# A change to a kernel

A Trainium2 kernel in raw Bass. Each change is traced through the code before it is run; then its result is given, and at the end why.

## The inputs

From the reference program:

~~~python
D_MODEL = 1024
BATCH = 1
SEQ = 256
DEPTH = 2
CHUNK = 64
PLE_DIM = 256
N_A = DEPTH // 2
N_B = DEPTH - N_A
POOL_WINDOWS = (2, 4, 8, 16)
N_POOL_GROUPS = len(POOL_WINDOWS)
POOL_GROUP_DIM = D_MODEL // N_POOL_GROUPS
POOL_WMAX = max(POOL_WINDOWS)
SB_HEADS = 16
SB_HEAD_DIM = D_MODEL // SB_HEADS
SB_SCALE = SB_HEAD_DIM ** -0.5
Q_BLOCK = 128
EPS = 1e-6
MLA_HEADS = 8
MLA_NOPE = 64
MLA_ROPE = 32
MLA_V = 64
MLA_QK = MLA_NOPE + MLA_ROPE
MLA_Q_RANK = 256
MLA_KV_RANK = 128
ROPE_THETA = 10000.0
MOBA_HEADS = 8
MOBA_HEAD_DIM = 64
MOBA_W = MOBA_HEADS * MOBA_HEAD_DIM
MOBA_BLOCK = 256
MOBA_TOPK = 3
MOBA_Q_CHUNK = 16
S5_GROUP = 16
S5_GROUPS = D_MODEL // S5_GROUP
S5_STATE = 64
S5_CHUNK = 128
DT_MIN = 1e-3
DT_MAX = 1e-1
D_FF = 4 * D_MODEL
N_EVEN = (DEPTH + 1) // 2
N_ODD = DEPTH // 2
IN_SIZES = [MLA_Q_RANK, MLA_KV_RANK, MLA_ROPE, MOBA_W, MOBA_W, MOBA_W]
IN_COLS = sum(IN_SIZES)
IN_SPLITS = [int(v) for v in np.cumsum(IN_SIZES)[:-1]]
def setup_inputs(seed=0):
    out = dict(first_inputs(seed))
    for name, value in second_inputs(seed + 1).items():
        if name != "x":
            out[name + "_2"] = value
    return out
def setup_inputs(seed=0):
    import zlib
    import numpy as np
    out = dict(_drawn_inputs(seed))
    spreads = {}
    factors = {'a_norm': 2.715,
     'a_scale': 3.822,
     'kv_norm': 5.144,
     'k_norm': 8.0,
     'b_norm': 5.034,
     'b_q_norm': 8.0,
     'mix_norm_g_2': 6.69,
     'g_cq_2': 8.0,
     'g_ckv_2': 8.0,
     'g_qn_mla_2': 8.0,
     'g_kn_mla_2': 8.0,
     'g_qn_moba_2': 8.0,
     'g_kn_moba_2': 8.0,
     'lam_re_2': 64.0,
     'lam_im_2': 34.816,
     'log_dt_2': 39.88,
     'b_re_2': 46.808,
     'b_im_2': 50.288,
     'c_re_2': 48.664,
     'c_im_2': 51.8,
     'ffn_norm_g_2': 8.0}
    for name, (base, spread) in spreads.items():
        noise = np.random.default_rng([zlib.crc32(name.encode()), seed]).standard_normal(out[name].shape)
        drawn = base * np.exp(spread * noise) if base else spread * noise
        out[name] = __import__('jax').numpy.asarray(drawn.astype(out[name].dtype))
    for name, factor in factors.items():
        out[name] = (out[name] * factor).astype(out[name].dtype)
    return out
~~~

## The kernel

This version passes the check below. Parts that the changes do not touch are left out, as marked.

~~~python
from contextlib import ExitStack
import concourse.bass as bass
from concourse import mybir
F32 = mybir.dt.float32
BF16 = mybir.dt.bfloat16
F32R = mybir.dt.float32r
ALU = mybir.AluOpType
ACT = mybir.ActivationFunctionType
AX_X = mybir.AxisListType.X
P = 128
S, D = 256, 1024
NT = S // P
# ... lines 13 to 20 left out
MH, MQK, MNOPE, MROPE = 8, 96, 64, 32
# ... lines 22 to 26 left out
FC = 8
NB = FC * 2 * 4 * GI
# ... lines 29 to 31 left out
FS = tuple(2 * QS[m % 4] + m // 4 for m in range(FC))
UG_BLOCKS = (0, 2, 1, 3)
AHEAD = 3
MOBA_TURNS = {4: ("qmoba", 0), 5: ("qmoba", 1), 6: ("kmoba", 0), 7: ("kmoba", 1)}
BIG = -1.0e30
LAG = 2
HID_BANKS = (2, 2)
# ... lines 39 to 45 stand in the diff
            "d_skip": 8, "g_cq": 2, "g_ckv": 1, "k_norm": 1, "q_norm": 1, "qn_mla": 1, "kn_mla": 1,
            "qn_moba": 1, "kn_moba": 1}
VEC_AT = {}
for _n, _k in VEC_ROWS.items():
    VEC_AT[_n] = sum(VEC_ROWS[m] for m in VEC_AT)
NVEC = sum(VEC_ROWS.values())
CONST_COLS = {"ident": 128, "tneg": 128, "skip_at": 128, "mask_st": 128, "mask_ts": 128, "cos": 32, "sin": 32,
# ... lines 53 to 58 left out
def constants():
# ... lines 60 to 64 left out
    put("ident", np.eye(P))
# ... lines 66 to 85 left out
class Units:
    def __init__(self):
        self.at, self.bank, self.before, self.by, self.count = {}, [], [], [], []
        self.last, self.turn, self.banks, self.high = {}, 0, list(range(8)), {}
    def add(self, name, freed_by, bank=None):
        if freed_by == "av":
            self.high[name] = len(self.high) + 1
            freed_by = "v"
        if bank is None:
            bank = self.banks[self.turn % len(self.banks)]
            self.turn += 1
        q = len(self.bank)
        assert name not in self.at, name
        self.at[name] = q
        self.bank.append(bank)
        self.before.append(self.last.get(bank))
        self.by.append(freed_by)
        self.count.append(self.by.count(freed_by))
        self.last[bank] = q
    def done(self, name):
        return self.at[name] + 1
    def emptied(self, name):
        return self.count[self.at[name]]
    def freed_in_order(self, names):
        counts = sorted(self.count[self.at[name]] for name in names)
        for name, count in zip(names, counts):
# ... lines 112 to 130 left out
def plan():
# ... lines 132 to 185 left out
    u.banks, u.turn = [4, 5, 6, 7], 0
    u.add(("rmap", 0), "v", bank=0)
    for b in range(5):
        if b < 4:
            u.add(("ug", b), "v", bank=4 + b)
        if b >= 2:
            u.add(("inject", b - 2), "v", bank=2 + b)
    u.add(("inject", 3), "v", bank=7)
# ... lines 194 to 199 stand in the diff
        u.add(("state_outT", b), "a")
    u.banks, u.turn = list(range(8)), 0
    for h in range(2):
        gemm(u, ("val", h), 1, "v")
        if h:
            turned_in_two(u, ("ffn", 1), (0, 1))
# ... lines 206 to 268 left out
    def add(name, parts, reader):
        out.append((name, parts, reader))
# ... lines 271 to 311 left out
def program(nc, w, out):
# ... lines 313 to 331 left out
    with ExitStack() as ctx:
        def sb(name, shape, dt=F32):
            return ctx.enter_context(nc.sbuf_tensor(name, shape, dt))
        def sem(name):
            return ctx.enter_context(nc.semaphore(name))
        ps = [ctx.enter_context(nc.psum_tensor(f"bank{i}", [P, 512], F32)) for i in range(8)]
        x = sb("x", [P, NT, D])
        h = sb("h", [P, NT, D])
        sp_hi = nc.alloc_sbuf_tensor_at("sp_hi", [P, 4, 384], F32R, offset=nc.sbuf_base)
        sp_lo = nc.alloc_sbuf_tensor_at("sp_lo", [P, 4, 384], F32R, offset=nc.sbuf_base + 4 * KC * S)
        hT = sb("hT", [P, 2, KC, S], F32R)
        hT_hi, hT_lo = hT[:, 0], hT[:, 1]
        ple_rows = nc.alloc_sbuf_tensor_at("ple_rows", [P, 2, D], F32, offset=nc.sbuf_base)
        xg_at = nc.alloc_sbuf_tensor_at("xg_at", [P, 8 * S], F32, offset=nc.sbuf_base)
        hidT_hi = sb("hidT_hi", [P, 4, S], F32R)
        hidT_lo = sb("hidT_lo", [P, 4, S], F32R)
        work = sb("work", [P, 12288])
        aux = sb("aux", [P, 5504])
        ring = sb("ring", [P, RING, BLK])
        split_at = nc.sbuf_base
        whi = sb("whi", [P, PARTS, BLK // 2], F32R)
        wlo = sb("wlo", [P, PARTS, BLK // 2], F32R)
        spare = nc.alloc_sbuf_tensor_at("spare", [P, 2, PARTS, BLK // 2], F32, offset=split_at)
        sig = sb("sig", [P, 2, 512])
        pT = sb("pT", [P, 2, 2, S])
        tneg_r = nc.alloc_sbuf_tensor_at("tneg_r", [P, P], F32R, offset=nc.sbuf_base)
        vrows = sb("vrows", [NVEC, P])
        vcols = sb("vcols", [P, NVEC])
        cst = sb("cst", [P, NCONST])
        bf = sb("bf", [P, 3, P], BF16)
        allneg = sb("allneg", [P, P])
        inv = sb("inv", [P, 2, NT])
        half_neg = sb("half_neg", [P, 32])
        ssq = sb("ssq", [P, 6, NT])
        ms = sb("ms", [P, 6, NT])
        rstd = sb("rstd", [P, 6, NT])
        ssh = sb("ssh", [P, 32])
        msh = sb("msh", [P, 32])
        rsh = sb("rsh", [P, 32])
        lowss = sb("lowss", [P, 4])
        lowms = sb("lowms", [P, 4])
        lowr = sb("lowr", [P, 4])
        nmax = sb("nmax", [P, 2, MH, NT])
        den = sb("den", [P, 2, MH, NT])
        rden = sb("rden", [P, 2, MH, NT])
        pa = sb("pa", [P, 2 * GQ, L + 1])
# ... lines 378 to 383 stand in the diff
        fade8 = sb("fade8", [P, GQ])
        block_landed = [[sem(f"block_landed{i}{half}") for half in "ab"] for i in range(RING)]
        (pe_done, act_emptied, dve_emptied, tables_landed, p_landed, pools_landed, vecs_landed,
         masks_ready, gains_ready, x_updated, ssq_ready, ms_ready, rstd_ready, headms_ready, headr_ready,
         heads_normed, logs_ready, sp_ready, lowms_ready, lowr_ready, max_ready, f2_done, halves_ready,
         dt_ready, zr_ready, exp_ready, angle_ready, sin_ready, s5_landed, inputs_scaled,
         injects_made, readouts_made, zeros_ready, zeros_stored, x_chunked, rows_ready, skips_scaled, states_ready,
         regrouped, waves_turned, waves_ready, fades_ready, gelu_ready,
         act_step, dve_step, pool_step, out_stored) = (
            sem(n) for n in (
                "pe_done", "act_emptied", "dve_emptied", "tables_landed", "p_landed",
# ... lines 395 to 401 left out
        val_landed = [sem(f"val_landed{b}") for b in range(2)]
        toep_landed = [sem(f"toep_landed{s}") for s in range(4)]
        readout_stored, taps_stored = ([sem(f"{n}_stored{b}") for b in range(2)] for n in ("readout", "taps"))
        x_half_landed = [sem(f"x_half_landed{b}") for b in range(2)]
        piece_landed = [sem(f"piece_landed{kk}") for kk in range(4)]
        ident_landed, piece_high, piece_low = (sem(n) for n in ("ident_landed", "piece_high", "piece_low"))
        ple_landed, lam_landed = sem("ple_landed"), sem("lam_landed")
        high_made, low_made, high_turned, inv_ready, gelu_high, relu_ready, first_used, exps_ready = (
# ... lines 410 to 415 stand in the diff
        def half_of(g):
            name = split_names[g // 2]
            n = size[name] // 2
            return name, slice(n * (g % 2), n * (g % 2) + n), (slice(None), g % PARTS, slice(0, n))
        def raw_rows(g):
            name, cols, _ = half_of(g)
# ... lines 422 to 432 left out
        ident, tneg = const("ident"), const("tneg")
# ... lines 434 to 455 left out
        junk = xg_at[:, 0:1024]
# ... lines 457 to 464 left out
        prods = aux[:, 4864:5376].rearrange("p (n k c) -> p n k c", n=4, k=4)
        scaled = work[:, 4096:6144].rearrange("p (n f c) -> p n f c", n=4, f=FC)
        s5_gain = work[:, 10240:10752].rearrange("p (f c) -> p f c", f=FC)
        xch = aux[:, 1024:3072].rearrange("p (j n) -> p j n", j=L)
        xg = xg_at[:, :].rearrange("p (l i j) -> p l i j", l=16, j=L)
        ug = work[:, 2048:4096].rearrange("p (g c) -> p g c", g=G)
# ... lines 471 to 476 stand in the diff
        toep_slot = [(2 * order["val", 0] + part) % PARTS for part in range(2)]
        val_rows = work[:, 4096:8192].rearrange("p (b n) -> p b n", b=2)
        rmap = row_scales[:, 0:NC]
        rrow = row_scales[:, NC:2 * NC].rearrange("p (t c) -> p t c", t=NT)
        yc = work[:, 0:2048].rearrange("p (f j n) -> p f j n", f=2, j=L)
# ... lines 482 to 484 left out
        def _(sp):
            def toep_in(part, pairs=(0, 1)):
                if part == 0:
# ... lines 488 to 491 left out
                for b in range(2):
                    sp.wait_ge(taps_stored[b], 16 * (part + 1))
                for pair in pairs:
                    for s in range(4):
                        rows = bass.AP(tensor=w["scratch_taps"].tensor, ap=[[1024, GI], [64, L], [1, 512]],
                                       offset=((2 * part + pair) * P + 32 * s) * 1024 + 64)
                        if part or pair:
                            sp.wait_ge(toep_landed[s], 16 * (2 * part + pair))
                        sp.dma_start(spare[:, pair, toep_slot[part], 512 * s:512 * s + 512], rows)\
# ... lines 501 to 516 left out
            for n, (name, parts, _) in enumerate(blocks):
# ... lines 518 to 524 left out
                if name == ("readout", 1):
# ... lines 526 to 528 left out
                    for t in range(NT):
                        for nb in range(2):
                            sp.wait_ge(dve_emptied, u.emptied(("acc", 0, 2 * t + nb)))
# ... lines 532 to 563 left out
                if name[0] == "readout":
                    for b in range(2):
                        sp.wait_ge(readout_stored[b], 32 * (name[1] + 1))
                    for q, (at, src) in enumerate(parts):
# ... lines 568 to 572 left out
                        if name[1] and q == 1:
                            sp.wait_ge(pe_done, done(("inject", 3)))
# ... lines 575 to 587 left out
            for k, (t, c0, c1) in enumerate(OUT_PIECES):
                sp.wait_ge(dve_emptied, u.emptied(("acc", 1, k)))
# ... lines 590 to 592 left out
        def _(pe):
            def begin(name):
                before = u.before[u.at[name]]
                if before is not None and u.by[before] == "a":
                    pe.wait_ge(act_emptied, u.count[before])
                elif before is not None:
                    pe.wait_ge(dve_emptied, u.count[before])
                return bank(name)
            def emptied(name):
                if u.by[u.at[name]] == "a":
                    pe.wait_ge(act_emptied, u.emptied(name))
                else:
                    pe.wait_ge(dve_emptied, u.emptied(name))
# ... lines 606 to 672 left out
            pe.transpose(b[:, 0:NVEC], vrows[:, :], ident[0:NVEC, 0:NVEC]).then_inc(pe_done, 1)
# ... lines 674 to 745 left out
            def stick_logits(c):
                pair = [begin(("logits", 2 * c + odd)) for odd in range(2)]
# ... lines 748 to 837 left out
            def moba_scores(i):
                pair = [begin(("scores", i + odd)) for odd in range(2)]
# ... lines 840 to 1023 left out
            def tap_product(n):
                b = begin(("toep", n))
                part, half = n // 2, n % 2
                wt = [spare[:, pair, toep_slot[part], :].rearrange("p (s j m h o) -> p s j m h o", s=4, j=L, m=2, h=GH)
                      for pair in range(2)]
                for s in range(4):
                    for q in range(4):
                        rows = slice(32 * QS[q], 32 * QS[q] + 32)
                        last = pe.matmul(b[rows, s * P:(s + 1) * P].rearrange("p (j o) -> p j o", j=L),
                                         ug[:, GQ * half + 8 * QS[q] + 4 * part + s, :], wt[q // 2][:, s, :, q % 2, half, :],
                                         start=(s == 0), stop=False, skip_group_check=True)
                last.then_inc(pe_done, 1)
            def read_out(part, halves, quarters):
                wr = weights(("readout", part), 32, P)
                for s in range(4):
                    for r in range(2):
                        for half in halves:
                            rows = slice(GP * half, GP * half + GP)
                            for q in quarters:
                                to = slice(32 * QS[q], 32 * QS[q] + 32)
                                last = pe.matmul(bank(("state_out", 2 * part + half))[to, s * P:(s + 1) * P],
                                                 states[rows, 8 * (4 * part + q) + 4 * r + s, :], wr[rows, 8 * q + 4 * r + s, :],
                                                 start=False, stop=(r == 1), skip_group_check=True)
                            if s == 3 and r == 1 and q == 3:
                                last.then_inc(pe_done, 1)
            def state_turn(n):
                b = begin(("state_outT", n))
                half = n // 2
                for part in range(2):
                    emptied(("state_out", 2 * part + half))
# ... lines 1054 to 1061 stand in the diff
            for part in range(2):
                for s in range(4):
                    pe.wait_ge(toep_landed[s], 32 * (part + 1))
                for half in range(GH):
                    tap_product(2 * part + half)
# ... lines 1067 to 1077 stand in the diff
                    pe.wait_ge(states_ready, 3)
                    weights_here(("readout", 1))
                    read_out(1, (0, 1), (2, 3))
            for n in range(4):
                state_turn(n)
            for hh in range(2):
# ... lines 1084 to 1088 left out
        def _(act):
            steps_done = [0]
            def link(ins):
                steps_done[0] += 1
                ins.then_inc(act_step, 1)
                act.wait_ge(act_step, steps_done[0])
            def filled(name):
                act.wait_ge(pe_done, done(name))
                return bank(name)
            def copy_out(name, dst, src=None, scale=1.0, func=ACT.Copy):
                b = filled(name)
                act.activation(dst, b[:, :] if src is None else src, func, scale=scale).then_inc(act_emptied, 1)
            def turned_out(stage, pairs, units=(1, 3), width=P):
                for k in units:
                    b = filled(("T", stage, k))
                    for n, (dst, name, one) in enumerate(pairs):
                        if name is None:
                            ins = act.activation(dst[0:width, 2 * k:2 * k + 2, :].rearrange("p c s -> p (c s)"),
                                                 b[0:width, :], ACT.Copy)
                            continue
                        for cc in range(2):
                            c = 2 * k + cc
                            ins = act.activation(dst[0:width, c, :], b[0:width, cc * S:cc * S + S], ACT.Copy,
                                                 scale=gain(name, 0 if one else c, width))
                    ins.then_inc(act_emptied, 1)
            def turned_high(stage, name, units=range(4)):
                for k in units:
                    b = filled(("T", stage, k))
                    if name is None:
                        ins = act.activation(hT_hi[:, 2 * k:2 * k + 2, :].rearrange("p c s -> p (c s)"), b[:, :], ACT.Copy)
                    else:
                        for cc in range(2):
                            ins = act.activation(hT_hi[:, 2 * k + cc, :], b[:, cc * S:cc * S + S], ACT.Copy,
                                                 scale=gain(name, 2 * k + cc))
                    ins.then_inc(high_turned, 1)
            def fill(g):
# ... lines 1125 to 1138 left out
                if name[0] in gained:
                    for kk in range(4):
                        n = slice(512 * kk, 512 * kk + 512)
                        ins = act.activation(whi[at][:, n], ring[:, slot[name], cols][:, n], ACT.Copy,
                                             scale=gain(gained[name[0]], 4 * (g % 2) + kk))
                    ins.then_inc(high_made, 1)
# ... lines 1145 to 1166 left out
            act.wait_ge(dve_emptied, u.emptied("vec"))
# ... lines 1168 to 1350 left out
            def hidden_high(layer, n):
# ... lines 1352 to 1354 left out
                for k in range(2):
                    if HID_BANKS[layer] == 4:
                        act.wait_ge(hid_made, 2 * (FB * layer + n) + k + 1)
                    else:
                        act.wait_ge(dve_emptied, u.emptied((("f1", layer, n), 0, k)))
                    act.activation(to[:, 2 * k:2 * k + 2, :], hid[:, 2 * k:2 * k + 2, :], ACT.Copy).then_inc(hid_high, 1)
            def mlp(layer, m):
# ... lines 1362 to 1364 left out
                for i in range(FB + 1):
# ... lines 1366 to 1386 left out
                    if layer == 0 and i == 5:
                        act.preload_act_table_set("silu_and_others")
                        act.wait_ge(waves_turned, 1)
                        act.activation(waves[:, :, :], waves[:, :, :], ACT.Sin, scale=6.283185).then_inc(waves_ready, 1)
# ... lines 1391 to 1400 left out
            for t in range(NT):
                for nb in range(2):
                    act.wait_ge(dve_emptied, u.emptied(("acc", 0, 2 * t + nb)))
# ... lines 1404 to 1415 left out
            for n in (0, 1, 3):
# ... lines 1417 to 1419 left out
                part, half = n // 2, n % 2
# ... lines 1421 to 1459 left out
        def _(dve):
            steps_done = [0]
            def link(ins):
                steps_done[0] += 1
                ins.then_inc(dve_step, 1)
                dve.wait_ge(dve_step, steps_done[0])
            def filled(name):
                dve.wait_ge(pe_done, done(name))
                return bank(name)
            def emptied(name):
                dve.wait_ge(act_emptied, u.emptied(name))
            def turned_out(stage, pairs, units=(0, 2), width=P, chunks=8):
                for k in units:
                    b = filled(("T", stage, k))
                    for n, (dst, name, one) in enumerate(pairs):
                        if name is None:
                            ins = dve.tensor_copy(dst[0:width, 2 * k:2 * k + 2, :].rearrange("p c s -> p (c s)"),
                                                  b[0:width, :])
                            continue
                        for cc in range(min(2, chunks - 2 * k)):
                            c = 2 * k + cc
                            ins = dve.tensor_scalar(dst[0:width, c, :], b[0:width, cc * S:cc * S + S],
                                                    gain(name, 0 if one else c, width), None, ALU.mult)
                    ins.then_inc(dve_emptied, 1)
            def turned_low(stage, name, units=range(4)):
                for k in units:
                    b = bank(("T", stage, k))
                    dve.wait_ge(high_turned, u.high[("T", stage, k)])
                    for cc in range(2):
                        c = 2 * k + cc
                        ins = dve.scalar_tensor_tensor(out=hT_lo[:, c, :], in0=b[:, cc * S:cc * S + S],
                                                       scalar=1.0 if name is None else gain(name, c), in1=hT_hi[:, c, :],
                                                       op0=ALU.mult, op1=ALU.subtract)
                    ins.then_inc(dve_emptied, 1)
            def fill(g):
                name, cols, at = half_of(g)
                dve.wait_ge(high_made, g + 1)
                if name[0] in gained:
                    for kk in range(4):
                        n = slice(512 * kk, 512 * kk + 512)
                        ins = dve.scalar_tensor_tensor(out=wlo[at][:, n], in0=ring[:, slot[name], cols][:, n],
                                                       scalar=gain(gained[name[0]], 4 * (g % 2) + kk),
                                                       in1=whi[at][:, n], op0=ALU.mult, op1=ALU.subtract)
                    ins.then_inc(low_made, 1)
                    return
                dve.tensor_tensor(wlo[at], raw_rows(g), whi[at], ALU.subtract).then_inc(low_made, 1)
# ... lines 1506 to 1509 left out
            def refill_piece(name, half, kk):
# ... lines 1511 to 1514 left out
                ins = dve.tensor_tensor(wlo[at][:, n], raw_rows(g)[:, n], whi[at][:, n], ALU.subtract)
                if kk == 3:
                    ins.then_inc(low_made, 1)
# ... lines 1518 to 1524 left out
            def add_to_x(stage, nb_at, nb, t):
                b = filled((stage, nb, t))
                xs = x[:, t, nb_at * 512:(nb_at + 1) * 512]
                dve.tensor_tensor(xs, xs, b[:, :], ALU.add).then_inc(dve_emptied, 1)
            def s5_angles():
# ... lines 1530 to 1539 left out
                both, turns, o = lam[:, 10:12, :], lam[:, 12:14, :], lam[:, 6:8, :]
                link(dve.tensor_copy(lam[:, 11, :], lam[:, 4, :]))
                link(dve.tensor_scalar(turns, both, 1 / tau, magic, ALU.mult, ALU.add))
                link(dve.tensor_scalar(turns, turns, magic, None, ALU.subtract))
                link(dve.scalar_tensor_tensor(out=o, in0=turns, scalar=-c1, in1=both, op0=ALU.mult, op1=ALU.add))
# ... lines 1545 to 1550 left out
                link(dve.tensor_scalar(lam[:, 11, :], lam[:, 11, :], magic, None, ALU.subtract))
                link(dve.tensor_tensor(turn8[:, :], lam[:, 10, :], lam[:, 11, :], ALU.subtract))
            def waves_made(step):
                quarter, whole = (waves[:, n, :].rearrange("p (x c) -> p x c", c=NC) for n in range(2))
                if step == 0:
                    link(dve.tensor_tensor(whole, const("ramp").unsqueeze(1).broadcast_to([P, GQ, NC]),
                                           turn8[:, :].unsqueeze(2).broadcast_to([P, GQ, NC]), ALU.mult))
# ... lines 1558 to 1561 left out
                link(dve.tensor_scalar(fades, fades, 12582912.0, None, ALU.subtract))
                ins = dve.tensor_tensor(v, v, fades, ALU.subtract)
                if step == 1:
                    link(ins)
                else:
                    ins.then_inc(waves_turned, 1)
            def scaled_chunks(n):
                b = filled(("ug", n))
# ... lines 1570 to 1595 stand in the diff
                        one, two = (v[:, r, m].rearrange("p m (q c) -> p m q c", c=NC)[:, :, :, 0:NC - 1]
                                    for v in (spun, crossed))
                        to = states[:, 32 * pair:32 * pair + 32, :].rearrange("p (m r q) c -> p r m q c", m=4, r=2)[:, r, m, :, 1:NC]
                        ins = dve.tensor_tensor(to, one, two, op)
                    ins.then_inc(states_ready, 1)
                    dve.wait_ge(states_ready, (2 if m.start == 0 else 3) if pair else 1)
            def s5_powers():
# ... lines 1603 to 1627 left out
                link(dve.tensor_tensor(e2, e2, lam[:, 4, :], ALU.subtract))
                dve.tensor_tensor(lam[:, 6, :], c, b2, ALU.mult)
                dve.tensor_tensor(lam[:, 7, :], e2, b2, ALU.mult)
                for m in (1, 2, 4):
                    ar, ai = re[:, 0:m, :], im[:, 0:m, :]
                    br, bi = (v[:, m - 1:m, :].broadcast_to([P, m, GQ]) for v in (re, im))
                    for n, (p1, p2) in enumerate(((ar, br), (ai, bi), (ar, bi), (ai, br))):
                        ins = dve.tensor_tensor(prods[:, n, 0:m, :], p1, p2, ALU.mult)
                    link(ins)
                    dve.tensor_tensor(re[:, m:2 * m, :], prods[:, 0, 0:m, :], prods[:, 1, 0:m, :], ALU.subtract)
                    link(dve.tensor_tensor(im[:, m:2 * m, :], prods[:, 2, 0:m, :], prods[:, 3, 0:m, :], ALU.add))
            def s5_inputs():
# ... lines 1640 to 1648 left out
                both = bb[:, 0:NB].rearrange("p (f r q i) -> p f r q i", f=FC, r=2, q=4)
# ... lines 1650 to 1661 left out
                dve.tensor_tensor(halves[:, :, 0, :], scaled[:, 0], scaled[:, 1], ALU.subtract).then_inc(inputs_scaled, 1)
                dve.tensor_tensor(halves[:, :, 1, :], scaled[:, 2], scaled[:, 3], ALU.add).then_inc(inputs_scaled, 1)
            def s5_inject(f):
# ... lines 1665 to 1675 left out
                for r in range(2):
                    other = b[:, 4 - 4 * r:8 - 4 * r].unsqueeze(3).broadcast_to([P, 4, GI, L])
                    dve.tensor_tensor(at[:, 4 * r:4 * r + 4], ai[:, 4 * r:4 * r + 4], other, ALU.mult)
                link(dve.tensor_tensor(to, ar, b.unsqueeze(3).broadcast_to([P, 8, GI, L]), ALU.mult))
                dve.tensor_tensor(injects[f], injects[f], t2, ALU.add).then_inc(injects_made, 1)
            def s5_taps(f):
                for half in range(GH):
                    b = filled(("taps", f, half))
                    pair = f // 2
                    if pair >= 2:
                        dve.wait_ge(taps_stored[pair % 2], 16 * (pair // 2))
                    elif pair:
# ... lines 1688 to 1690 left out
                    to = taps[:, pair % 2, :].rearrange("p (k m h o) -> p k m h o", k=L, m=2, h=GH)[:, :, f % 2, half, :]
                    dve.scalar_tensor_tensor(out=to, in0=const("skip_at").rearrange("p (k o) -> p k o", k=L),
                                             scalar=s5_cols[:, 0, 2 * f + half:2 * f + half + 1],
                                             in1=b[:, 0:P].rearrange("p (k o) -> p k o", k=L),
                                             op0=ALU.mult, op1=ALU.add).then_inc(dve_emptied, 1)
            dve.memset(allneg[:, :], -1.0).then_inc(masks_ready, 1)
            b = filled("vec")
            dve.tensor_copy(vcols[:, :], b[:, 0:NVEC]).then_inc(dve_emptied, 1)
            dve.wait_ge(dve_emptied, 1)
            for half in range(2):
                for kk in range(4):
                    if kk < 2:
                        turned_low("a", "a_norm", (2 * half + kk,))
                    n = slice(512 * kk, 512 * kk + 512)
                    raw = ring[:, 0, 2048 * half + 512 * kk:2048 * half + 512 * kk + 512]
                    dve.wait_ge(high_made if kk == 3 else piece_high, half + 1 if kk == 3 else 3 * half + kk + 1)
                    dve.tensor_tensor(wlo[:, half, n], raw, whi[:, half, n], ALU.subtract)\
# ... lines 1708 to 1712 left out
            means(0)
            refills(("u", 0))
            s5_angles()
            refills(("u", 1))
            s5_powers()
            refills(("za", 0))
# ... lines 1719 to 1724 stand in the diff
            dve.tensor_copy(tneg_r[:, :], tneg).then_inc(masks_ready, 1)
            for nb in range(2):
                for t in range(NT):
                    b = filled(("mixed", nb, t))
                    emptied(("za", nb, t))
                    dve.tensor_tensor(h[:, t, nb * 512:(nb + 1) * 512], b[:, :], z_tok[:, t, nb * 512:(nb + 1) * 512],
                                      ALU.mult).then_inc(dve_emptied, 1)
# ... lines 1732 to 1738 left out
            def gate_in(name, t, nb, other, free):
# ... lines 1740 to 1743 left out
                ins = dve.tensor_tensor(s, s, other, ALU.mult)
                if free:
                    ins.then_inc(dve_emptied, 1)
                    dve.wait_ge(dve_emptied, u.emptied(free))
                else:
                    link(ins)
# ... lines 1750 to 1780 left out
            def half_scale(tokens, nb):
                qh, _, n = half_heads(tokens, nb)
                dve.wait_ge(headr_ready, headnorms[0])
                dve.tensor_tensor(qh, qh, rsh[:, n].rearrange("p (t h) -> p t h", t=NT).unsqueeze(3)
                                  .broadcast_to([P, NT, NH // 2, HD]), ALU.mult).then_inc(heads_normed, 1)
# ... lines 1786 to 1813 left out
            for j in range(NH // 2 + LAG + 1):
                for n in ((0,), (1, 2), ())[min(j, 2)]:
                    nb, t = divmod(n, NT)
                    b = filled(("ple1", nb, t))
                    dve.tensor_copy(pl_tok[1][:, t, 512 * nb:512 * nb + 512], b[:, :]).then_inc(dve_emptied, 1)
# ... lines 1819 to 1830 left out
                for i in (2 * j, 2 * j + 1):
                    if i < NH:
                        dve.wait_ge(sp_high, i + 1)
                        dve.tensor_tensor(sp_lo[:, i % 4, :], sps[:, i % 4, :], sp_hi[:, i % 4, :],
                                          ALU.subtract).then_inc(sp_low, 1)
                if j > LAG + 1 and (j - LAG) % 2 == 0:
# ... lines 1837 to 1839 left out
                    dve.tensor_tensor(hv, b[:, :].rearrange("p (n t d) -> p n t d", n=4, t=NT), zv, ALU.mult)\
                        .then_inc(dve_emptied, 1)
# ... lines 1842 to 1874 left out
            def rotate(a1, a2, out1, out2, n, spread):
                cs, sn = (const(name).rearrange("p (t c) -> p t c", t=NT) for name in ("cos", "sin"))
                part = [ropes[:, k, :, 0:n, :] for k in range(4)]
                if n > 1:
                    cs, sn = (a.unsqueeze(2).broadcast_to([P, NT, n, 16]) for a in (cs, sn))
                else:
                    part = [a[:, :, 0, :] for a in part]
                for o, a, c in zip(part, (a1, a2, a1, a2), (cs, sn, sn, cs)):
                    ins = dve.tensor_tensor(o, a, c, ALU.mult)
                link(ins)
                if spread:
                    part = [a.unsqueeze(2).broadcast_to([P, NT, MH, 16]) for a in part]
# ... lines 1887 to 1907 left out
            def row_scale(name, count):
                buf, n, width = rows_of(name)
                dve.wait_ge(headr_ready, count)
# ... lines 1911 to 1935 left out
            def soft_out(m):
# ... lines 1937 to 1941 left out
                dve.tensor_tensor(h[:, :, 256 * m:256 * m + 256].rearrange("p t (n d) -> p n t d", d=HD),
                                  b[:, :].rearrange("p (n t d) -> p n t d", n=4, t=NT),
                                  rd.unsqueeze(3).broadcast_to([P, 4, NT, HD]), ALU.mult).then_inc(dve_emptied, 1)
            for i in range(2 * MH + AHEAD + 1):
# ... lines 1946 to 1949 left out
                if i >= AHEAD and i - AHEAD < 2 * MH:
                    b = filled(("probsT", i - AHEAD))
                    dve.tensor_copy(probsT[:, (i - AHEAD) % 3, :], b[:, 0:384]).then_inc(dve_emptied, 1)
# ... lines 1953 to 1968 left out
            def hidden_low(layer, n):
                high, low = hid_parts(n)
                for k in range(2):
                    c = slice(2 * k, 2 * k + 2)
                    dve.wait_ge(hid_high, 2 * (FB * layer + n) + k + 1)
                    dve.tensor_tensor(low[:, c, :], hid[:, c, :], high[:, c, :], ALU.subtract).then_inc(hid_low, 1)
            def squared(layer, i):
                before = FB * HID_BANKS[0] * layer + HID_BANKS[layer] * i
                for n in range(HID_BANKS[layer]):
                    b = bank((("f1", layer, i), 0, n))
                    dve.wait_ge(relu_ready, before + n + 1)
                    if HID_BANKS[layer] == 2:
                        pair = hid[:, 2 * n:2 * n + 2, :].rearrange("p c s -> p (c s)")
                        dve.tensor_tensor(pair, b[:, :], pair, ALU.mult).then_inc(dve_emptied, 1)
                        continue
                    dve.tensor_tensor(hid[:, n, :], b[:, 0:S], hid[:, n, :], ALU.add).then_inc(dve_emptied, 1)
                    if n >= 2:
                        k = n - 2
                        pair = hid[:, 2 * k:2 * k + 2, :]
                        dve.wait_ge(dve_emptied, u.emptied((("f1", layer, i), 0, 2 * k + 1)))
                        dve.scalar_tensor_tensor(out=pair, in0=pair, scalar=0.0, in1=pair, op0=ALU.max, op1=ALU.mult)\
                            .then_inc(hid_made, 1)
            def mlp(layer, m):
# ... lines 1992 to 2019 left out
                for k, (t, c0, c1) in enumerate(OUT_PIECES):
                    b = filled(("acc", layer, k))
                    xs = x[:, t, c0:c1]
                    dve.scalar_tensor_tensor(out=xs, in0=b[:, :], scalar=inv[:, layer, t:t + 1],
                                             in1=xs, op0=ALU.mult, op1=ALU.add).then_inc(dve_emptied, 1)
# ... lines 2025 to 2039 left out
            b = filled(("rmap", 0))
            dve.tensor_copy(rmap, b[:, 0:NC]).then_inc(dve_emptied, 1)
            dve.wait_ge(dve_emptied, u.emptied(("rmap", 0)))
            for n in range(3):
                scaled_chunks(n)
            dve.wait_ge(waves_ready, 1)
            dve.wait_ge(fades_ready, 2)
            dve.wait_ge(regrouped_by_act, 2)
# ... lines 2048 to 2055 stand in the diff
                            b[:, :].rearrange("p (g j o) -> p j g o", g=4, j=L)).then_inc(dve_emptied, 1)
            dve.wait_ge(first_gelus, 1)
            link(dve.tensor_copy(hT_hi[:, 0, :], ybuf[:, 0, :]))
            dve.tensor_tensor(hT_lo[:, 0, :], ybuf[:, 0, :], hT_hi[:, 0, :], ALU.subtract).then_inc(gelu_ready, 1)
            for n in range(4):
                if n == 2:
                    refill(("f2", 0, FB - 1), 0)
                c = slice(2 * n if n else 1, 2 * n + 2)
                dve.wait_ge(gelu_high, n + 1)
                dve.tensor_tensor(hT_lo[:, c, :], ybuf[:, c, :], hT_hi[:, c, :], ALU.subtract).then_inc(gelu_ready, 1)
# ... lines 2066 to 2077 left out
        def _(pool):
# ... lines 2079 to 2092 left out
            for k in range(4):
                n = slice(16 * (k % 2), 16 * (k % 2) + 16)
# ... lines 2095 to 2106 left out
            for pair in range(FC // 2):
                pool.dma_start(w["scratch_taps"][pair, :, 0:512], taps[:, 1, :]).then_inc(zeros_stored, 16)
            def store_taps(pair):
                pool.wait_ge(dve_emptied, u.emptied(("taps", 2 * pair + 1, 1)))
                pool.dma_start(w["scratch_taps"][pair, :, 512:1024], taps[:, pair % 2, :]).then_inc(taps_stored[pair % 2], 16)
            for f in range(FC):
                if f == 6:
                    pool.wait_ge(exp_ready, 2)
                    pool.wait_ge(waves_turned, 1)
                    pool.tensor_copy(fades, fade8[:, :].unsqueeze(2).broadcast_to([P, GQ, NC])).then_inc(fades_ready, 1)
# ... lines 2117 to 2130 left out
                pool.tensor_tensor(to, ar, c.unsqueeze(2).broadcast_to([P, 8, L + 1, GI]), ALU.mult).then_inc(pool_step, 1)
# ... lines 2132 to 2135 left out
                pool.tensor_tensor(to, to, at, ALU.subtract).then_inc(readouts_made, 1)
# ... lines 2137 to 2144 left out
def s5_layouts(inputs):
    import numpy as np
    def both(re, im):
# ... lines 2148 to 2193 left out
~~~

## The check

Each version is built for the chip and then run in the instruction-level simulator with its race detector on. The run must end, and the outputs must be finite and agree with the reference within bounds. A version can fail by a data race, a semaphore race, a deadlock, NaN or inf, wrong values, a read of memory that it has not written, or a refusal by the build. The simulator fills memory that was never written with NaN and refuses most reads of bytes that still belong to an earlier tile.

## Change 1, to the kernel above

~~~diff
--- before.py
+++ after.py
@@ -39,7 +39,7 @@
 LATE_TURN = 1
 REACH = 144
 WARM, HOLD = 9, 5
-KEEP = (0, 3, 12, 5)
+KEEP = (0, 3, 5, 0)
 SPLIT = ("u", "za", "a_out", "gate0", "k", "v", "q", "zb", "b_out", "gate1", "wc", "wq", "wk", "wv", "w_o",
          "val", "gate", "f1", "f2")
 VEC_ROWS = {"a_norm": 8, "a_scale": 8, "kv_norm": 8, "b_norm": 8, "mix0": 8, "ffn0": 8, "mix1": 8, "ffn1": 8,
@@ -194,6 +194,9 @@
     for part in range(2):
         for n in (2 * part, 2 * part + 1):
             u.add(("toep", n), "", bank=n)
+        if part == 0:
+            for r in range(2):
+                u.add(("driven", r), "v", bank=4 + r)
         for n in (2 * part, 2 * part + 1):
             u.add(("state_out", n), "v" if n == 2 else "a", bank=n)
     for b in range(4):
@@ -378,6 +381,7 @@
         pb = sb("pb", [P, 2 * GQ, L + 1])
         bb = sb("bb", [P, NB + GI])
         cs = sb("cs", [P, NB])
+        negated = sb("negated", [P, P])
         row_scales = sb("row_scales", [P, 2 * NC])
         s5_cols = sb("s5_cols", [P, 2, 2 * FC])
         turn8 = sb("turn8", [P, GQ])
@@ -410,6 +414,7 @@
             sem(n) for n in ("high_made", "low_made", "high_turned", "inv_ready", "gelu_high", "relu_ready",
                              "first_used", "exps_ready"))
         regrouped_by_act, first_gelus = sem("regrouped_by_act"), sem("first_gelus")
+        second_spun = sem("second_spun")
         sp_high, sp_low = sem("sp_high"), sem("sp_low")
         hid_made, hid_high, hid_low = sem("hid_made"), sem("hid_high"), sem("hid_low")
         gained = {"k": "kv_norm", "v": "kv_norm", "q": "b_norm", "zb": "b_norm"}
@@ -471,6 +476,8 @@
         states = aux[:, 0:2048].rearrange("p (x c) -> p x c", c=NC)
         spun, crossed, driven = (aux[:, 2240 + 1024 * n:3264 + 1024 * n].rearrange("p (r m c) -> p r m c", r=2, m=4)
                                  for n in range(3))
+        spins = ((spun, crossed), tuple(xg_at[:, 1024 * n:1024 * n + 1024].rearrange("p (r m c) -> p r m c", r=2, m=4)
+                                        for n in range(2)))
         faded = pT[:, :, :, :].rearrange("p l k s -> p (l k s)").rearrange("p (r m c) -> p r m c", r=2, m=4)
         waves = h
         fades = sig[:, :, :].rearrange("p b (x c) -> p (b x) c", c=NC)
@@ -1054,8 +1061,8 @@
                 for jj in range(4):
                     last = pe.transpose(b[:, jj * P:(jj + 1) * P], yc[:, half, 4 * (n % 2) + jj, :], ident)
                 last.then_inc(pe_done, 1)
-            def keep_busy(count):
-                emptied(("inject", 1))
+            def keep_busy(count, done_driven=False):
+                emptied(("driven" if done_driven else "inject", 1))
                 for _ in range(count):
                     pe.matmul(bank(("inject", 0))[:, :], hT_hi[:, 0, 0:P], hT_hi[:, 0:2, :].rearrange("p c s -> p (c s)"),
                               start=True, stop=True, skip_group_check=True)
@@ -1067,11 +1074,18 @@
                 if part == 0:
                     weights_here(("readout", 0))
                     keep_busy(KEEP[2])
+                    pe.wait_ge(second_spun, 1)
+                    for r in range(2):
+                        b = begin(("driven", r))
+                        for n in range(2):
+                            last = pe.matmul(b[:, :], negated[:, :] if r and n else ident,
+                                             spins[1][n][:, r].rearrange("p m c -> p (m c)"), start=(n == 0), stop=(n == 1))
+                        last.then_inc(pe_done, 1)
                     pe.wait_ge(states_ready, 1)
                     for half in range(GH):
                         read_out(0, (half,), range(4))
                 else:
-                    keep_busy(KEEP[3])
+                    keep_busy(KEEP[3], True)
                     pe.wait_ge(states_ready, 2)
                     weights_here(("readout", 1), first=True)
                     read_out(1, (0, 1), (0, 1))
@@ -1570,26 +1584,33 @@
                 to = ug.rearrange("p (q l) c -> p l q c", q=4)[:, 4 * UG_BLOCKS[n]:4 * UG_BLOCKS[n] + 4]
                 dve.tensor_tensor(to, b[:, :].rearrange("p (l q c) -> p l q c", l=4, q=4),
                                   rmap.unsqueeze(1).unsqueeze(1).broadcast_to([P, 4, 4, NC]), ALU.mult)                    .then_inc(dve_emptied, 1)
-            def spin_pair(pair):
-                cosines, sines = (waves[:, k, 512 * pair:512 * pair + 512].rearrange("p (m c) -> p m c", m=4) for k in range(2))
-                both = [v.unsqueeze(1).broadcast_to([P, 2, 4, 128]) for v in (cosines, sines)]
+            def rotations(pair):
+                return [waves[:, k, 512 * pair:512 * pair + 512].rearrange("p (m c) -> p m c", m=4).unsqueeze(1)
+                        .broadcast_to([P, 2, 4, 128]) for k in range(2)]
+            def spin_back(pair):
+                both, (spun, crossed) = rotations(pair), spins[pair]
                 for odd in range(2):
-                    name = ("inject", 2 * pair + odd)
-                    b = filled(name)[:, :].rearrange("p (m r c) -> p r m c", m=2, r=2)
+                    b = filled(("inject", 2 * pair + odd))[:, :].rearrange("p (m r c) -> p r m c", m=2, r=2)
                     m = slice(2 * odd, 2 * odd + 2)
                     dve.tensor_tensor(spun[:, :, m], b, both[0][:, :, m], ALU.mult)
-                    dve.tensor_tensor(crossed[:, :, m], b[:, ::-1], both[1][:, :, m], ALU.mult).then_inc(dve_emptied, 1)
+                    ins = dve.tensor_tensor(crossed[:, :, m], b[:, ::-1], both[1][:, :, m], ALU.mult)
+                    ins.then_inc(dve_emptied, 1)
                     if pair == odd == 0:
                         scaled_chunks(3)
                 dve.wait_ge(dve_emptied, u.emptied(("inject", 2 * pair + 1)))
-                dve.tensor_tensor(driven[:, 0], spun[:, 0], crossed[:, 0], ALU.add)
-                link(dve.tensor_tensor(driven[:, 1], spun[:, 1], crossed[:, 1], ALU.subtract))
+            def scan(pair, driven):
                 fade = fades[:, 16 * pair:16 * pair + 16, :].rearrange("p x c -> p (x c)")
                 for r in range(2):
-                    ins = dve.tensor_tensor_scan(faded[:, r].rearrange("p m c -> p (m c)"), fade,
-                                                 driven[:, r].rearrange("p m c -> p (m c)"), 0.0, ALU.mult, ALU.add)
-                link(ins)
-                for m in (slice(0, 2), slice(2, 4)) if pair else (slice(0, 4),):
+                    ins = dve.tensor_tensor_scan(faded[:, r].rearrange("p m c -> p (m c)"), fade, driven(r), 0.0, ALU.mult, ALU.add)
+                    if pair:
+                        ins.then_inc(dve_emptied, 1)
+                if pair:
+                    dve.wait_ge(dve_emptied, u.emptied(("driven", 1)))
+                else:
+                    link(ins)
+            def spin_on(pair, pieces):
+                both, (spun, crossed) = rotations(pair), spins[pair]
+                for m in pieces:
                     dve.tensor_tensor(spun[:, :, m], faded[:, :, m], both[0][:, :, m], ALU.mult)
                     link(dve.tensor_tensor(crossed[:, :, m], faded[:, ::-1, m], both[1][:, :, m], ALU.mult))
                     for r, op in enumerate((ALU.subtract, ALU.add)):
@@ -1719,6 +1740,7 @@
             s5_inputs()
             refill(("za", 1), 0)
             dve.wait_ge(tables_landed, 16)
+            dve.tensor_scalar(negated[:, :], ident, -1.0, None, ALU.mult)
             dve.tensor_copy(bf[:, 0, :], ident).then_inc(masks_ready, 1)
             dve.tensor_copy(bf[:, 1, :], const("mask_st")).then_inc(masks_ready, 1)
             dve.tensor_copy(bf[:, 2, :], const("mask_ts")).then_inc(masks_ready, 1)
@@ -2048,8 +2070,15 @@
             for b in range(2):
                 dve.wait_ge(taps_stored[b], 32)
             dve.memset(states[:, :, 0:1], 0.0)
-            for pair in range(2):
-                spin_pair(pair)
+            spin_back(0)
+            dve.tensor_tensor(driven[:, 0], spun[:, 0], crossed[:, 0], ALU.add)
+            link(dve.tensor_tensor(driven[:, 1], spun[:, 1], crossed[:, 1], ALU.subtract))
+            scan(0, lambda r: driven[:, r].rearrange("p m c -> p (m c)"))
+            spin_back(1)
+            dve.sem_inc(second_spun, 1)
+            spin_on(0, (slice(0, 4),))
+            scan(1, lambda r: filled(("driven", r))[:, :])
+            spin_on(1, (slice(0, 2), slice(2, 4)))
             refill(("f2", 0, FB - 2), 1)
             b = filled(("state_out", 2))
             dve.tensor_copy(yc[:, 0, :, 64:128].rearrange("p j (g o) -> p j g o", g=4),
~~~

### Trace

1. The hunks in order.
   - `KEEP` becomes `(0, 3, 5, 0)`.
   - `plan()` gains units `("driven", 0)` and `("driven", 1)`, freed by "v", in banks 4 and 5, between `toep` 0,1 and `state_out` 0,1.
   - `negated` [128,128] F32 and semaphore `second_spun` are added.
   - `spins` gives pair 1 its own `spun` and `crossed` in `xg_at`.
   - `keep_busy` can wait on `driven` 1. PE adds four matmuls.
   - DVE's `spin_pair` is cut into `spin_back`, `scan` and `spin_on`, and reordered. `negated` is filled after the tables land.

2. Do the PE increments match the unit order? `done(name)` is the index plus one. PE issues `tap_product(0)`, `tap_product(1)`, driven 0, driven 1, then `read_out(0, ...)` for halves 0 and 1. The plan adds toep 0,1, driven 0,1, state_out 0,1, and part 1 then repeats without driven. Each driven unit has one `last.then_inc(pe_done, 1)` after its second matmul, so the numbering agrees.

3. Do the DVE increments match the "v" counts?
   - The plan gives rmap, ug0, ug1, ug2, inject0, ug3, inject1, inject2, inject3, driven0, driven1, state_out 2.
   - DVE runs rmap, `scaled_chunks` 0, 1, 2, then inject 0, `scaled_chunks(3)`, inject 1, injects 2 and 3 in `spin_back(1)`, and the two scans of pair 1. `state_out` 2 follows.
   - Taking rmap as v0+1, inject3 is v0+9, driven1 is v0+11 and state_out 2 is v0+12 on both sides. The pair 0 scans add nothing, since `if pair:` guards the increment.

4. Banks 4 and 5. The `inject` units use bank `2 + b`, so inject 0 is in 4 and inject 1 in 5. `begin(("driven", r))` waits on `dve_emptied` for that inject. `keep_busy(KEEP[2])` writes bank 4 with five matmuls before driven 0. Both are PE writes with `start=True`, and matmuls complete in order, so driven 0 clears and overwrites.
   Could a later `keep_busy` overwrite driven 0 before its scan? Part 1 passes `True`, waiting on driven 1's emptying, and its count is now 0. `state_outT` 0 next takes bank 4 with `before` = driven 0, by "v", so `begin` waits for the scan.

5. Is there a same-bank collision between PE and DVE? DVE scans bank 4 only after driven 0 is done, while PE may be writing bank 5. The read-outs write banks 0 to 3. The banks stay apart.

6. Arithmetic. For r=0 both stationaries are `ident`: spun + crossed. For r=1, n=1 uses `negated`: spun − crossed. That equals the old pair of DVE operations. Both operands are F32, the moving side is 4 × 128 = 512 columns, and the output is one whole bank. The second matmul has `start=False` on bits set by the first, so it adds. Identity is symmetric, so the transposed stationary does not matter. `negated` needs all 128 columns, and `ident` is 128 wide.

7. Is `second_spun` a true completion signal? The Trainium skill's PSUM page warns that an increment on a sequencer instruction does not wait for the engine work ahead of it. Here `spin_back(1)` ends with `dve.wait_ge(dve_emptied, u.emptied(("inject", 3)))`, met only by the completion increment of the final `crossed` write. The writes before it are older on a strict FIFO datapath, the last `spun` included. `sem_inc` comes after that wait, so the data has landed. It is incremented once and waited at 1, so no other increment can meet the wait.

8. Who else owns `xg_at[:, 0:2048]`? It spans 8192 bytes: `hidT_hi` and `hidT_lo`, 4096 each. It also carries `xg` and, in its first 1024 words, `junk`.
   - `xg` is the regrouped input of the `ug` units. `scaled_chunks(3)` inside `spin_back(0)` runs `filled(("ug", 3))`, the last of the four, before any write by `spin_back(1)`. DVE also waited `regrouped_by_act` at 2. The lines producing `ug` are left out, but four blocks of four cover the 16 `l` entries.
   - The `junk` squares of this norm precede rmap. The next `hidT` writes belong to layer 1's MLP, which needs the S5 output and hence `states_ready` at 3.
   No printed line leaves another user live.

9. Are the pair 1 buffers reused too early? `spin_on(1)` writes `spun` and `crossed` in `xg_at`, which PE read for driven. `scan(1)` called `filled` for both units, so those reads are complete. `spin_on(0)` uses the other buffers in `aux`, columns 2240 to 4287, and does not touch PE's operands.

10. Is `faded` ordered? `scan(0)` ends in `link`, which covers both scans. `spin_back(1)` does not touch `faded`. `spin_on(0)` reads it and ends with a wait on `states_ready` ≥ 1, after its dependent operations. Only then does `scan(1)` overwrite it. That scan ends with a wait on driven 1's count, and `spin_on(1)` reads after it. The pieces of pair 1 raise `states_ready` to 2 and 3, and DVE waits for 2 at `m.start == 0`, then 3. The values match the PE waits 1, 2, 3.

11. `driven` in SBUF is now pair 0 only. Its two inputs are covered by the wait on inject 1, and the second operation's `link` covers both results before the scan.

12. Legality of the scan: `fade` is in SBUF, `b[:, :]` is the single PSUM input, and the output is SBUF, all starting at partition 0. VectorE may take one tensor input from PSUM. Shapes are 512 against 512.

13. Deadlock? PE waits for `second_spun`, which DVE reaches after injects 2 and 3, already issued. DVE's `scan(1)` waits for driven, issued before PE's wait on `states_ready`. That wait needs `spin_on(0)`, which stands before `scan(1)` and needs nothing from driven. In part 1 PE waits for driven 1 emptied, which DVE does with no further PE work. No cycle forms.

14. `negated` is written after `tables_landed` and long before `second_spun`, on the same engine, so PE's read is ordered. It adds 512 bytes per partition. `RING` and `PARTS` are left out, so the total cannot be formed.

15. The riskiest new access is `spin_back(1)` writing over `xg_at`. It is closed by `filled(("ug", 3))` through `scaled_chunks(3)`, with the later PE reads closed by `filled(("driven", r))`. Residual risk lies in unseen users of that region and in SBUF space. The forecast is that the check will be passed.

Verdict before the run: it passes the check (chance of passing: 86 in 100).

### Result

The version passed the check.

## Why change 1 passed

A near version failed with a data race:

~~~text
PsumBankConflict: PSUM bank conflict (core 0): PE WRITE(bank0) and the earlier Activation READ(bank0) both use PSUM bank 0, partitions 0-31, and nothing orders them: the earlier instruction is Activation instruction #445 and engine PE is only synchronized with Activation instructions through #444.
Prior Instruction I-7099 : ACT Activation wait:S[pe_done]>=273 out=[dt.float32@work_set:[[12288, 128], [128, 8], [1, 64]]] in=[dt.float32@bank0_set:[[512, 128], [16, 8], [128, 4], [1, 16]], 0, 1, 0] func=ActivationFunctionType.Copy  update:S[act_emptied]++1
[cut]
~~~

From that version to this one:

~~~diff
--- before.py
+++ after.py
@@ -193,9 +193,9 @@
     u.add(("inject", 3), "v", bank=7)
     for part in range(2):
-        if part:
+        for n in (2 * part, 2 * part + 1):
+            u.add(("toep", n), "", bank=n)
+        if part == 0:
             for r in range(2):
                 u.add(("driven", r), "v", bank=4 + r)
-        for n in (2 * part, 2 * part + 1):
-            u.add(("toep", n), "", bank=n)
         for n in (2 * part, 2 * part + 1):
             u.add(("state_out", n), "v" if n == 2 else "a", bank=n)
~~~

PE signals every unit through the one counter `pe_done`, and readers wait for `u.at[name] + 1`. The order of `u.add` calls must therefore equal the order of PE increments; this rule comes from the code. PE issues toep 0 and 1, driven 0 and 1, then state_out 0 and 1. The plan adds `("driven", r)` under `if part == 0:`, after the toep loop and before the state_out loop, so the two orders agree.

The near version added driven under `if part:`, ahead of toep 2 and 3, so in the plan state_out 0 directly followed toep 1. Its wait value was two too low and equalled the count after driven 0's increment. ScalarE, waiting `S[pe_done]>=273`, could then read bank 0 before `read_out(0, ...)` had finished writing it. The message names that read and an unordered PE write to bank 0. The write is very likely a `read_out(0, ...)` matmul, though the PE instruction is cut off. The Trainium skill's PSUM page says such an overlap of two engines in one bank and quadrant is a hardware error.

The new `xg_at` buffers are guarded by `filled(("ug", 3))` inside `scaled_chunks(3)`, and the PE reads of them by `filled(("driven", r))`.

The trace in hindsight. Step 2 decided it: it sets the plan's toep, driven, state_out order beside PE's increments, the very match the near version broke. Step 3 recounts correctly: inject 3 is v0+9, driven 1 is v0+11, state_out 2 is v0+12.



Step 8 rested on left-out lines for the place of the `junk` squares, the producers of `ug`, and the later `hidT` writes. Step 14 could not form the space total. The pass settles in the simulator that the build found room and that no other user of `xg_at` collides. Timing on a chip was not run.

To carry over. When a change adds a PE unit to a plan that turns list position into a semaphore value, compare the `u.add` order with the order of the PE increments, and count the freeing engine's increments the same way.
